# A change to a kernel

A Trainium2 kernel in Tile. Each change is traced through the code before it is run; then its result is given, and at the end why.

## The inputs

From the reference program:

~~~python
D_MODEL = 1024
BATCH = 1
SEQ = 512
DEPTH = 2
GRID_W = 64
CTX_LEN = 256
HEAD_DIM = 64
NA_HEADS = 6
NA_DIM = NA_HEADS * HEAD_DIM
NA_ROWS = 8
NA_COLS = 16
NA_QBLOCK = 16
NA_KSPAN = 32
HG_HEADS = 6
HG_DK = 64
HG_DV = 64
HG_DIM = HG_HEADS * HG_DV
HG_CHUNK = 64
CONV_DIM = 256
CONV_WIDTH = 3
MIX_DIM = NA_DIM + HG_DIM + CONV_DIM
N_EXPERTS = 16
EXPERT_DIM = 512
EC_CAPACITY_FACTOR = 2
ROPE_BASE = 10000.0
NORM_EPS = 1e-6
N_MOD = 6
N_A_LAYERS = DEPTH // 2
N_B_LAYERS = DEPTH - N_A_LAYERS
A_HEADS = D_MODEL // (2 * HEAD_DIM)
A_VDIM = 2 * HEAD_DIM
A_QK_WIDTH = A_HEADS * 2 * HEAD_DIM
A_V_WIDTH = A_HEADS * A_VDIM
B_HEADS = D_MODEL // HEAD_DIM
B_WIDTH = B_HEADS * HEAD_DIM
FFN_HIDDEN = 256 * ((8 * D_MODEL // 3 + 255) // 256)
BLOCK_Q = 128
NUM_BUCKETS = 32
MAX_DISTANCE = 128
N_MOD_2 = 9
EPS = 1e-6
_drawn_inputs = setup_inputs
def setup_inputs(seed=0):
    out = dict(first_inputs(seed))
    for name, value in second_inputs(seed + 1).items():
        if name != "x":
            out[name + "_2"] = value
    return out
def setup_inputs(seed=0):
    import zlib
    import numpy as np
    out = dict(_drawn_inputs(seed))
    spreads = {}
    factors = {'na_q_norm': 8.0,
     'na_k_norm': 8.0,
     'na_rpb': 6.395,
     'hg_norm': 3.269,
     'norm_g_2': 7.381,
     'a_lambda_2': 37.638,
     'a_subln_g_2': 25.517,
     'kv_ada_b_2': 7.976,
     'kv_norm_g_2': 8.0,
     'final_g_2': 8.079}
    for name, (base, spread) in spreads.items():
        noise = np.random.default_rng([zlib.crc32(name.encode()), seed]).standard_normal(out[name].shape)
        drawn = base * np.exp(spread * noise) if base else spread * noise
        out[name] = jnp.asarray(drawn.astype(out[name].dtype))
    for name, factor in factors.items():
        out[name] = (out[name] * factor).astype(out[name].dtype)
    return out
~~~

## The kernel

This version passes the check below. Parts that the changes do not touch are left out, as marked.

~~~python
import math
from itertools import cycle
from contextlib import ExitStack, contextmanager
import numpy as np
import concourse.bass as bass
import concourse.tile as tile
from concourse import mybir
F32 = mybir.dt.float32
F32R = mybir.dt.float32r
I32 = mybir.dt.int32
BF16 = mybir.dt.bfloat16
AF = mybir.ActivationFunctionType
OP = mybir.AluOpType
AX = mybir.AxisListType
D, T, TC, KD = 1024, 512, 256, 8
TA = T + TC
# ... lines 17 to 46 left out
    def tile(self, shape, dtype, tag, name=None, bufs=None):
        return self.pool.tile(list(shape), dtype, tag=tag, name=name or tag, bufs=bufs or self.bufs[tag])
class Net:
    def __init__(self, tc, es, a, out):
# ... lines 51 to 53 left out
        self.thread, self.turns = ("f", "small"), None
        self.cp = es.enter_context(tc.tile_pool(name="cp", bufs=1))
        self.sp = es.enter_context(tc.tile_pool(name="sp", bufs=1))
        self.rp = es.enter_context(tc.tile_pool(name="rp", bufs=2))
        self.gp = es.enter_context(tc.tile_pool(name="gp", bufs=2))
        self.ap = Slots(es.enter_context(tc.tile_pool(name="ap", bufs=1)), {"h": 16, "x": 8})
        self.block1_pools = es.enter_context(ExitStack())
# ... lines 61 to 71 left out
    def psum(self, name, ps):
        if not ps:
            yield
            return
        with self.tc.tile_pool(name=name + "ps", bufs=1, space=bass.MemoryType.PSUM, reuse_waits="tile") as p:
            old, self.pp = getattr(self, "pp", None), Slots(p, ps)
            yield
            self.pp = old
    def later(self, by=LATER):
        return self.tc.high_priority(offset=-by)
    def bank(self, tag=None):
        if tag is None:
            tag = next(self.turns) if self.turns else self.thread[0]
        return self.pp.tile([128, 512], F32, tag)
    @contextmanager
    def on(self, psum, small):
        old, self.thread = self.thread, (psum, small)
        yield
        self.thread = old
    def tmp(self, tag, n=T, dtype=F32, name=None):
        pool = self.tp if tag in self.tp.bufs else self.ac if tag == "c" else self.ap
        return pool.tile([128, n], dtype, tag, name)
    def raw(self, src):
        t = self.rp.tile([128, 2048], F32, tag="raw", name="raw")
        n = src.shape[-1]
        self.nc.sync.dma_start(t[:, :n], src)
        return t[:, :n]
    def const(self, name, shape, src=None):
        t = self.cp.tile(list(shape), F32, name=name)
        if src is not None:
            self.nc.sync.dma_start(t, src)
        return t
    def small(self, w=8):
        tag = self.thread[1]
        return self.sp.tile([128, 16], F32, tag=tag, name=tag, bufs={"small": 20, "hsmall": 10}[tag])[:, :w]
# ... lines 107 to 109 left out
    def consts(self):
        nc, a = self.nc, self.a
        self.vecs = self.const("vecs", (128, NVEC), a["vecs"])
        self.ident = self.const("ident", (128, 128), a["ident"])
# ... lines 114 to 118 left out
    def cond(self, name):
        cb = self.gp.tile([128, D], F32, tag="cb", name="cb", bufs=2)
        src = self.a[name]
        def load():
            self.paced(self.nc.gpsimd.dma_start(cb, bass.AP(tensor=src.tensor, offset=src.offset, ap=[[0, 128], [1, D]])), True)
# ... lines 124 to 126 left out
    def gemv(self, wT, tiles, targets):
        nc = self.nc
        before = None
        for t in list(tiles) + [None]:
# ... lines 131 to 133 left out
            if before is not None:
                for cb, dst, bias in targets:
                    at = dst[:, before[1]:before[1] + 1]
                    w = self.junk.shape[-1]
                    part = self.sp.tile([128, 2], F32, tag="part", name="part", bufs=4)
                    for j in range(D // w):
                        js = slice(w * j, w * j + w)
                        self.paced(nc.vector.scalar_tensor_tensor(self.junk, before[0][:, js], 1.0, cb[:, js], op0=OP.mult,
                                                                  op1=OP.mult, accum_out=part[:, j:j + 1] if w < D else at))
                    if w < D:
                        nc.vector.tensor_add(at, part[:, 0:1], part[:, 1:2])
            if t is None:
                for cb, dst, bias in targets:
                    lo, hi = tiles[0], tiles[-1] + 1
                    nc.vector.tensor_add(dst[:, lo:hi], dst[:, lo:hi], bias[:, lo:hi])
            before = g, t
            yield
    def paced(self, ins, wait=False):
# ... lines 152 to 154 left out
    def fill(self, n):
        self.due += n
        while self.due >= 1 and self.background:
# ... lines 158 to 160 left out
            except StopIteration:
                self.background.pop(0)
# ... lines 163 to 166 left out
    def first_mods(self):
# ... lines 168 to 172 left out
        p, row = self.bank(), self.tmp("row")
# ... lines 174 to 180 left out
        nc.scalar.activation(row, p, AF.Copy)
        b = self.bank()
        for k in range(4):
            nc.tensor.transpose(b[:, 128 * k:128 * k + 128], row[:, 128 * k:128 * k + 128], self.ident)
        bv = b.rearrange("p (k j r e) -> p e r j k", k=4, j=4, e=2)
        for e, n in enumerate(("lat", "ctx")):
            nc.vector.tensor_add(self.mods[n, 0][:, :16].rearrange("p (j k) -> p j k", k=4), bv[:, e, 0],
                                 self.vec("b_mod0", 0, 16).rearrange("p (j k) -> p j k", k=4))
    def split(self, src, nk):
        hi, lo = [], []
        for k0 in range(0, nk, 4):
            n = min(4, nk - k0)
            wh, wl = (self.wsplit.tile([128, 4, 128], F32R, tag=n, name=n) for n in ("wh", "wl"))
            self.split_act(src[:, k0:k0 + n], wh[:, :n], wl[:, :n])
# ... lines 195 to 197 left out
    def split_act(self, src, hi, lo):
        self.nc.scalar.activation(hi, src, AF.Copy)
        self.nc.vector.tensor_tensor(lo, src, hi.bitcast(F32), op=OP.subtract)
    def mm3(self, out, w, h, ks, first=True, last=True):
        nc = self.nc
        (wh, wl), (hh, hl) = w, h
        ks = list(ks)
        for k in ks:
            nc.tensor.matmul(out, wh[k], hh[k], start=(first and k == ks[0]), stop=False)
            nc.tensor.matmul(out, wh[k], hl[k], start=False, stop=False)
            self.last = nc.tensor.matmul(out, wl[k], hh[k], start=False, stop=(last and k == ks[-1]))
# ... lines 209 to 228 left out
    def newton(self, y, v):
        nc = self.nc
        w = v.shape[-1]
        nc.vector.tensor_scalar(y.bitcast(I32), v.bitcast(I32), -0.5, 1597463007.0, op0=OP.mult, op1=OP.add)
        t = self.small(w)
        for _ in range(3):
            nc.vector.tensor_mul(t, y, y)
            nc.vector.scalar_tensor_tensor(t, t, -0.5, v, op0=OP.mult, op1=OP.mult)
            nc.vector.scalar_tensor_tensor(y, t, 1.5, y, op0=OP.add, op1=OP.mult)
    def inv_rms(self, st, tag=None, paced=False, cs=slice(None)):
        nc = self.nc
        acc = st["acc"][:, cs]
        nt = acc.shape[-1] // 128
        p = self.bank(tag)
        for j, s in enumerate((acc, st["last"])):
            for i in range(nt):
                t = nc.tensor.matmul(p[:, i:i + 1], s[:, i * 128:(i + 1) * 128], self.ones,
                                     start=(j == 0 and i == 0), stop=(j == 1 and i == nt - 1), skip_group_check=True)
                if paced:
                    self.paced(t)
        v, y = self.small(nt), self.small(nt)
        nc.vector.tensor_scalar(v, p[:, :nt], 1.0 / D, EPS, op0=OP.mult, op1=OP.add)
        self.newton(y, v)
        return y
    def spread(self, y, paced=False):
        nt = y.shape[-1]
        r = self.bank()[:, :nt * 128]
        for i in range(nt):
            t = self.nc.tensor.transpose(r[:, i * 128:(i + 1) * 128], y[:, i:i + 1].to_broadcast([128, 128]), self.ident)
# ... lines 258 to 265 left out
    def normed(self, x, r, A, B, split=True, pool=None, tag=None):
# ... lines 267 to 270 left out
        for k in range(KD):
            if split:
# ... lines 273 to 275 left out
                nc.scalar.activation(hi, d, AF.Identity, bias=B[:, k:k + 1])
                nc.vector.scalar_tensor_tensor(lo, d, B[:, k:k + 1], hi.bitcast(F32), op0=OP.add, op1=OP.subtract)
                hl.append(lo)
            else:
                hi = pool.tile([128, n], F32, tag)
                nc.vector.scalar_tensor_tensor(hi, x[k], A[:, k:k + 1], r, op0=OP.mult, op1=OP.mult)
                nc.scalar.activation(hi, hi, AF.Identity, bias=B[:, k:k + 1])
            hh.append(hi)
# ... lines 284 to 287 left out
    def normed_half(self, h, r, A, B, cs):
        nc = self.nc
        for k, (hi, lo) in enumerate(zip(*h)):
            d = self.tmp("t")[:, :T // 2]
            nc.vector.scalar_tensor_tensor(d, self.x[k][:, cs], A[:, k:k + 1], r, op0=OP.mult, op1=OP.mult)
            nc.scalar.activation(hi[:, cs], d, AF.Identity, bias=B[:, k:k + 1])
            nc.vector.scalar_tensor_tensor(lo[:, cs], d, B[:, k:k + 1], hi[:, cs].bitcast(F32), op0=OP.add,
# ... lines 295 to 302 left out
    def mod_scale(self, w, sc):
        t = self.cp.tile([128, KD], F32, name=f"ms{self.n}")
        self.n += 1
        self.nc.vector.scalar_tensor_tensor(t, sc, 1.0, w, op0=OP.add, op1=OP.mult)
        return t
    def residual(self, x, k, p, gate, st, cs=None):
        xs, p = (x[k][:, cs], p[:, cs]) if cs else (x[k], p)
        self.nc.vector.scalar_tensor_tensor(xs, p, gate[:, k:k + 1], xs, op0=OP.mult, op1=OP.add)
        if st is not None:
            self.sq_add(st, xs, k, cs)
    def by_halves(self, tiles, h, ks, done=None):
        ks = list(ks)
        for cs in HALVES:
            hs = [{k: t[k][:, cs] for k in ks} for t in h]
            for f, ws, b in tiles:
                self.mm3(b[:, cs], ws, hs, ks)
                if done:
                    done(f, b, cs)
            if done:
                done(None, None, cs)
    def transposed(self, dst, src, n, tag=None):
        nc = self.nc
        p = self.bank(tag)
        for j in range(n):
            nc.tensor.transpose(p[:, j * 128:(j + 1) * 128], src[:, j * 128:(j + 1) * 128], self.ident)
        nc.scalar.activation(dst, p[:, :n * 128].rearrange("p (j m) -> p j m", m=128), AF.Copy)
    def split_mix(self, mix):
        hh, hl = [None] * KD, [None] * KD
        for k in range(KD):
            hh[k], hl[k] = self.ap.tile([128, T], F32R, "h"), self.ap.tile([128, T], F32R, "h")
            self.split_act(mix[k], hh[k], hl[k])
        return hh, hl
    def project(self, w, nf, h, evac, ks=range(KD), tags="m", head=""):
        first = []
        for f2 in range(nf // 2):
            r = self.raw(w[f2]).rearrange("p (e k m) -> p e k m", e=2, k=8)
            for e in range(2):
                f = 2 * f2 + e
                ws = self.split(r[:, e], 8)
                if f < len(head):
                    first.append((f, ws, self.bank(head[f])))
                    if f < len(head) - 1:
                        continue
                    self.by_halves(first, h, ks)
# ... lines 347 to 350 left out
                else:
                    b = self.bank(tags[f % len(tags)])
                    self.mm3(b, ws, h, ks)
# ... lines 354 to 363 left out
    def lower_bounds(self):
        nc = self.nc
        self.lb = {}
        for dr in range(2):
# ... lines 368 to 374 left out
            nc.scalar.activation(sp, sp, AF.Exp, scale=-1.0)
            nc.scalar.activation(sp, sp, AF.Ln, bias=1.0)
            nc.vector.scalar_tensor_tensor(A, d, 0.0, sp, op0=OP.max, op1=OP.add)
# ... lines 378 to 405 left out
    def mix_in(self, l, h, hc, na, hg, cv, mix, mixc, need):
        nc = self.nc
        w = self.a[f"w_in{l}"]
        for f2 in range(15):
            raw = self.raw(w[f2]).rearrange("p (e k m) -> p e k m", e=2, k=8)
            for e in range(2):
                n, p = ORDER[2 * f2 + e]
                ctx = need or n in ("nk", "nv", "hf", "hb", "hi")
                with self.later(-LATER - 400 if l + f2 + e == 0 else -1000):
                    ws = self.split(raw[:, e], 8)
                b, bc = self.bank("m"), self.bank("m")[:, :TC] if ctx else None
                for ks in (range(4), range(4, 8)):
                    for o, v in ((b, h), (bc, hc)):
                        if o is not None:
                            self.mm3(o, ws, v, ks, ks[0] == 0, ks[-1] == 7)
                if n[0] == "n":
                    for key, s in (("l", b), ("c", bc)):
                        if s is not None:
                            t = na[p][n, key] = self.tmp("ev" if key == "l" else "evc", s.shape[-1])
                            nc.scalar.activation(t, s, AF.Copy)
                elif n[0] == "c":
                    self.conv(l, n, p, b, bc, cv[p], mix, mixc)
                else:
# ... lines 429 to 434 left out
                    for s, sl in ((bc, slice(0, TC)), (b, slice(TC, TA))):
# ... lines 436 to 439 left out
                        else:
                            nc.scalar.activation(t[:, sl], s, AF.Copy, scale=0.125 if n == "hq" else 1.0)
                self.fill(self.rate)
                yield
    def head_rstd(self, segs, n, tag="nt"):
        nc = self.nc
        nt = [s.shape[-1] // 128 for s in segs]
        p = self.bank()
        j = 0
        for s, m in zip(segs, nt):
# ... lines 450 to 454 left out
        v, y = self.small(2 * j), self.small(2 * j)
        nc.vector.tensor_scalar(v, p[:, :2 * j], 1.0 / n, EPS, op0=OP.mult, op1=OP.add)
        self.newton(y, v)
        out, j = [], 0
        for m in nt:
# ... lines 460 to 463 left out
            for i in range(m):
                nc.tensor.transpose(b[:, i * 128:(i + 1) * 128], yb[:, i * 128:(i + 1) * 128], self.ident)
            j += m
            out.append(b)
        return out
    def na_prepare(self, l, p, d, need):
        nc = self.nc
        for n in ("nq", "nk"):
            w = self.vec(f"na_{n[1]}_norm{l}")
            if n == "nq":
                w8 = self.small(1)
# ... lines 475 to 478 left out
            for s, rb in zip(segs, rs):
                if s.shape[-1] == TC:
                    d[n, "o"] = s
                nc.vector.scalar_tensor_tensor(s, s, w, rb, op0=OP.mult, op1=OP.mult)
                if s.shape[-1] == TC:
# ... lines 484 to 486 left out
                u = self.tmp("nt")
                nc.vector.tensor_mul(u, pr, self.sin)
                nc.vector.tensor_mul(s, s, self.cos)
                if n == "nq":
# ... lines 491 to 498 left out
        for g in range(2):
            t = self.tmp("nt")
            for q in range(2):
                k0 = KSTART[2 * g + q]
                nc.scalar.activation(t[:, 256 * q:256 * q + 256].rearrange("p (r c) -> p r c", c=32),
                                     bv[:, :, k0:k0 + 32], AF.Copy)
            v = self.tmp("nv").rearrange("p (q m) -> p q m", q=4)
            self.transposed(v, t, 4)
            d["v"].append(v)
        d["vc"] = self.tmp("nvc", TC).rearrange("p (q m) -> p q m", q=2)
# ... lines 509 to 517 left out
    def na_bias(self, nb, e, v):
        s = nb[:, e, 8 * v:8 * v + 249]
        view = bass.AP(tensor=s.tensor, offset=s.offset + 7 * 31 + 31, ap=[s.ap[0], [-31, 8], [-1, 32]])
        t = self.tp.tile([128, 8, 32], F32, "bias")
        self.nc.vector.tensor_tensor(t, view, self.namask[:, v].unsqueeze(1).to_broadcast([128, 8, 32]), op=OP.add)
        return t
    def na_attention(self, l, p, d, mix, mixc, need):
        nc = self.nc
        q = d["nq"]
        k = d["nk"].rearrange("p (r c) -> p r c", c=64)
        nb = self.na_bias_load(l, p)
        bias, P = {}, {}
        m = mix[p] = self.ap.tile([128, T], F32, "x", "mix")
        mv = m.rearrange("p (r j c) -> p j r c", r=8, j=4)
        def scores(j):
            v = (0, 1, 1, 2)[j]
            S = [self.bank(), self.bank()]
            for e in range(2):
                if (e, v) not in bias:
                    bias[e, v] = self.na_bias(nb, e, v)
            for part in range(2):
# ... lines 539 to 558 stand in the diff
                t = self.tmp("nt").rearrange("p (c m) -> p c m", c=4)
                self.transposed(t, P[j, e], 4)
                pt.append(t)
            po = self.bank()[:, :128]
            for c in range(4):
                for e in range(2):
                    es = slice(64 * e, 64 * e + 64)
                    vt = d["v"][j // 2][:, 2 * (j % 2) + c, es] if c < 2 else d["vc"][:, c - 2, es]
                    nc.tensor.matmul(po[es], vt, pt[e][:, c], start=(c == 0), stop=(c == 3), skip_group_check=True)
            nc.scalar.activation(mv[:, j], po.rearrange("p (r c) -> p r c", r=8), AF.Copy)
        for j in range(5):
            if j < 4:
                scores(j)
            if j:
                values(j - 1)
        if need:
            self.ctx_attention(p, d, mixc)
    def ctx_attention(self, p, d, mixc):
        nc = self.nc
        P = {}
# ... lines 579 to 594 stand in the diff
            for e in range(2):
                t = self.tmp("nt", TC).rearrange("p (c m) -> p c m", c=2)
                self.transposed(t, P[i, e], 2)
                pt.append(t)
            po = self.bank()[:, :128]
            for c in range(2):
                for e in range(2):
                    es = slice(64 * e, 64 * e + 64)
                    nc.tensor.matmul(po[es], d["vc"][:, c, es], pt[e][:, c], start=(c == 0), stop=(c == 1),
                                     skip_group_check=True)
            nc.scalar.activation(m[:, qs], po, AF.Copy)
        scores(0)
        scores(1)
        values(0)
        values(1)
    def conv(self, l, n, p, b, bc, d, mix, mixc):
        nc = self.nc
        o, _ = VEC[f"conv_w{l}"]
        for key, s in (("l", b), ("c", bc)):
# ... lines 614 to 616 left out
            if n == "cc":
                d[key] = self.tmp("ev" if key == "l" else "kt", m)
                nc.scalar.activation(d[key], s, AF.Copy)
            elif n == "cu":
# ... lines 621 to 625 left out
                nc.vector.scalar_tensor_tensor(y[:, 1:], z[:, :m - 1], w[0], y[:, 1:], op0=OP.mult, op1=OP.add)
                nc.vector.scalar_tensor_tensor(y[:, :m - 1], z[:, 1:], w[2], y[:, :m - 1], op0=OP.mult, op1=OP.add)
# ... lines 628 to 631 left out
    def hg_gates(self, l, p, S):
        nc = self.nc
        z, c = S[:, 0::3], S[:, 1:3]
        ls = self.tmp("ls", 2 * TA).rearrange("p (s t) -> p s t", s=2)
        nc.scalar.activation(ls, z, AF.Abs)
        nc.scalar.activation(ls, ls, AF.Exp, scale=-1.0)
        nc.scalar.activation(ls, ls, AF.Ln, bias=1.0)
        nc.vector.scalar_tensor_tensor(ls, z, 0.0, ls, op0=OP.min, op1=OP.subtract)
        nc.vector.tensor_sub(z, ls, z)
        if l:
            for dr in range(2):
                A, C, CA = self.lb[dr]
                nc.scalar.activation(c[:, dr], ls[:, dr], AF.Abs, bias=CA[:, p:p + 1])
            nc.scalar.activation(c, c, AF.Exp, scale=-1.0)
            nc.scalar.activation(c, c, AF.Ln, bias=1.0)
            for dr in range(2):
                A, C, CA = self.lb[dr]
                nc.vector.tensor_scalar(ls[:, dr], ls[:, dr], C[:, p:p + 1], A[:, p:p + 1], op0=OP.add, op1=OP.max)
            nc.vector.tensor_add(ls, ls, c)
        for dr in range(2):
            for i in range(6):
                cs = slice(128 * i, 128 * i + 128)
                nc.vector.tensor_tensor_scan(c[:, dr, cs], self.ones.to_broadcast([128, 128]), ls[:, dr, cs], 0.0,
                                             OP.mult, OP.add)
        tot = self.small(12).rearrange("p (s c) -> p s c", s=2)
        nc.vector.tensor_copy(tot, c[:, :, 127::128])
        nc.vector.tensor_sub(c[:, 1], c[:, 1], ls[:, 1])
        if l:
            for dr in range(2):
                C = self.lb[dr][1][:, p:p + 1]
                nc.scalar.activation(ls[:, dr], z[:, dr], AF.Exp, bias=C)
            C = [self.lb[dr][1][:, p:p + 1] for dr in range(2)]
            nc.vector.scalar_tensor_tensor(S[:, 0], S[:, 0], C[0], S[:, 1], op0=OP.add, op1=OP.subtract, reverse1=True)
            nc.vector.scalar_tensor_tensor(S[:, 3], S[:, 3], C[1], S[:, 2], op0=OP.add, op1=OP.add)
        else:
            nc.scalar.activation(ls, z, AF.Exp)
            nc.vector.tensor_sub(S[:, 0], S[:, 1], S[:, 0])
            nc.vector.tensor_add(S[:, 3], S[:, 2], S[:, 3])
        nc.vector.tensor_add(ls[:, 0], ls[:, 0], ls[:, 1])
        return tot, ls[:, 0]
    def hgrn(self, l, p, d, mix, mixc, need):
        nc = self.nc
        S, q = d["z"], d["hq"]
        tot, ks = self.hg_gates(l, p, S)
        m = mix[3 + p] = self.ap.tile([128, T], F32, "x", "mix")
        o = [None, m[:, :256], m[:, 256:]]
        segs, gs = [m], [d["hg"][:, TC:]]
        if need:
            o[0] = mixc[3 + p] = self.ac.tile([128, TC], F32, "c", "mixc")
            segs, gs = [m, o[0]], [d["hg"][:, TC:], d["hg"][:, :TC]]
        dk = self.small(12).rearrange("p (s c) -> p s c", s=2)
        nc.scalar.activation(dk, tot, AF.Exp)
        vt = self.tmp("hvt", TA).rearrange("p (c m) -> p c m", c=6)
        self.transposed(vt[:, :2], d["hi"][:, :TC], 2)
        self.transposed(vt[:, 2:], d["hi"][:, TC:], 4)
        kv = self.tmp("kv", 2 * TA).rearrange("p (s c m) -> p s c m", s=2, c=6)
        nc.gpsimd.memset(kv, 0.0)
        for g in range(3):
            self.hg_sums(g, S, tot, vt, kv)
        orders = ((0, 1, 2, 3, 4, 5), (1, 0, 5, 4, 3, 2))
        for dr in range(2):
            od = orders[dr]
            for i in range(1, 5):
                nc.vector.scalar_tensor_tensor(kv[:, dr, od[i]], kv[:, dr, od[i - 1]], dk[:, dr, od[i]:od[i] + 1],
                                               kv[:, dr, od[i]], op0=OP.mult, op1=OP.add)
        for g in range(0 if need else 1, 3):
            sl = slice(256 * g, 256 * g + 256)
            qt = self.tmp("t1").rearrange("p (s t) -> p s t", s=2)
            nc.scalar.activation(qt[:, 0], S[:, 1, sl], AF.Exp)
            self.hg_rest(qt[:, 1], tot[:, 1], S[:, 2], g)
            nc.vector.tensor_tensor(qt, qt, q[:, sl].unsqueeze(1).to_broadcast([128, 2, 256]), op=OP.mult)
            sc = self.hg_scores(g, q, S, ks)
# ... lines 704 to 713 left out
            for i in range(2):
                for e in range(2):
                    es, cs = slice(64 * e, 64 * e + 64), slice(128 * i, 128 * i + 128)
                    nc.tensor.matmul(po[es, cs], vt[:, 2 * g + i, es], sc[:, e, i], start=False, stop=False,
                                     skip_group_check=True)
            nc.scalar.activation(o[g], po, AF.Copy)
# ... lines 720 to 722 left out
    def hg_rest(self, dst, tot, c, g):
        for i in range(2):
            n = 2 * g + i
            self.nc.scalar.activation(dst[:, 128 * i:128 * i + 128], c[:, 128 * n:128 * n + 128], AF.Exp, scale=-1.0,
                                      bias=tot[:, n:n + 1])
    def hg_sums(self, g, S, tot, vt, kv):
# ... lines 729 to 732 left out
        self.hg_rest(ke[:, 0], tot[:, 0], S[:, 0], g)
        nc.scalar.activation(ke[:, 1], S[:, 3, sl], AF.Exp)
        for dr in range(2):
            for i in range(2):
                nc.tensor.transpose(pk[:, (2 * dr + i) * 128:(2 * dr + i + 1) * 128], ke[:, dr, i * 128:(i + 1) * 128],
                                    self.ident)
        kt = self.tmp("kt").rearrange("p (c m) -> p c m", c=4)
        nc.scalar.activation(kt, pk.rearrange("p (c m) -> p c m", c=4), AF.Copy)
        pv = self.bank()
        for dr in range(2):
            for i in range(2):
                for e in range(2):
                    es = slice(64 * e, 64 * e + 64)
                    nc.tensor.matmul(pv[es, (2 * dr + i) * 64:(2 * dr + i + 1) * 64], kt[:, 2 * dr + i, es],
                                     vt[:, 2 * g + i, es], start=True, stop=True)
        pv = pv[:, :256].rearrange("p (s c m) -> p s c m", s=2, c=2)
        for e in range(2):
            es = slice(64 * e, 64 * e + 64)
            nc.vector.tensor_copy(kv[es, :, 2 * g:2 * g + 2, es], pv[es])
    def hg_scores(self, g, q, S, ks):
# ... lines 753 to 757 left out
        for lv, b in enumerate((64, 32, 16, 8, 4, 2, 1)):
# ... lines 759 to 762 left out
            nc.vector.tensor_tensor(at(x, b, 256), at(S, 3 * TA + g0 + b, -2 * TA), at(S, r + TA, -TA - 1, 0),
                                    op=OP.subtract)
            nc.vector.tensor_tensor(at(x, 0, 256), at(S, r - 1, TA + 1, 0), at(S, g0, 2 * TA), op=OP.subtract)
            nc.scalar.activation(x, x, AF.Exp)
            nc.vector.tensor_mul(x[:, 1], x[:, 1], q[:, g0:g0 + 256])
            for i, e, es in pairs:
                for u in range(0, 128, max(32, min(128, 2 * b))):
# ... lines 770 to 772 left out
                    nc.tensor.matmul(out, x[es, 0, ws], x[es, 1, ws], start=True, stop=True)
        for i, e, es in pairs:
            for u in range(0, 128, 32):
                ws = slice(g0 + 128 * i + u, g0 + 128 * i + u + 32)
                nc.tensor.matmul(fine[e][u:u + 32, i, 5], ks[es, ws], q[es, ws], start=True, stop=True)
        t = self.tmp("sc").rearrange("p (e i m) -> p e i m", i=2, e=2)
        dg = self.tmp("dg", 128).rearrange("p (e i m) -> p e i m", i=2, e=2)
        for e in range(2):
            nc.scalar.activation(t[:, e], R[e], AF.Copy)
            f = self.tmp("kt", 384).rearrange("p (i l t) -> p i l t", i=2, t=32)
            nc.vector.tensor_tensor(f, fine[e], self.finemask.unsqueeze(1).to_broadcast([128, 2, 6, 32]), op=OP.mult)
            nc.vector.tensor_reduce(dg[:, e], f.rearrange("p i l t -> p i t l"), axis=AX.X, op=OP.add)
# ... lines 785 to 788 left out
    def mix_out(self, l, mix, mixc):
# ... lines 790 to 795 left out
        for f in range(8):
# ... lines 797 to 802 left out
            if f == 4 and l == 0:
                cx = self.load_x(a["ctxT"], TC, paced=True)
# ... lines 805 to 808 left out
        for f in range(8):
            b = self.bank("m")[:, :TC]
# ... lines 811 to 816 left out
    def load_x(self, src, n, ks=range(KD), queue=None, paced=False):
# ... lines 818 to 833 left out
    def slab(self, src, first=None):
# ... lines 835 to 850 left out
    def route_part(self, r, k):
        nc, x = self.nc, r["x"][k]
        nt = x.shape[-1] // 128
# ... lines 854 to 860 left out
        self.transposed(t, x, nt, tag=r["tag"])
        nc.sync.dma_start(r["scr"].rearrange("(i p) (k m) -> k p i m", p=128, m=128)[k], t)
    def route(self, r):
        nc = self.nc
        n, cap, p, tag, local = r["x"][0].shape[-1], r["cap"], r["p"], r["tag"], r["local"]
        nt, ne = n // 128, 128 // cap
# ... lines 867 to 875 left out
        mx, sm = self.small(nt), self.small(nt)
        bc = lambda t: t.unsqueeze(2).to_broadcast([128, nt, 16])
        nc.vector.tensor_reduce(mx, aff, axis=AX.X, op=OP.max)
        nc.vector.tensor_tensor(aff, aff, bc(mx), op=OP.subtract)
        nc.scalar.activation(aff, aff, AF.Exp)
        nc.vector.tensor_reduce(sm, aff, axis=AX.X, op=OP.add)
        nc.vector.reciprocal(mx, sm)
        nc.vector.tensor_tensor(aff, aff, bc(mx), op=OP.mult)
        pt = self.bank(tag)[:16, :n]
        for i in range(nt):
            nc.tensor.transpose(pt[:, i * 128:(i + 1) * 128], aff[:, i], self.ident)
        wk, cum, one = (self.tmp("t" if n == T else "c", n)[:16] for _ in range(3))
# ... lines 888 to 903 left out
        one = self.slots[cap].rearrange("p (e c) -> p e c", e=ne)
# ... lines 905 to 944 left out
                        nc.tensor.matmul(p[:, j * 128:(j + 1) * 128], u["row"][:, k * 128:(k + 1) * 128], dg,
                                         start=True, stop=True)
# ... lines 947 to 984 left out
        before = None
# ... lines 986 to 1024 left out
    def expert_mm(self, u, out, xg, w, start, stop):
        cap = u["cap"]
        for e in range(128 // cap):
            es, c = slice(e * cap, (e + 1) * cap), 0
# ... lines 1029 to 1032 left out
    def ffn(self, i, h, gate, st, after, head=""):
# ... lines 1034 to 1199 left out
    def diff_consts(self):
# ... lines 1201 to 1204 left out
        for e in range(2):
            nc.vector.scalar_tensor_tensor(self.junk[:, :64], lp[:, 128 * e:128 * e + 64], 1.0,
                                           lp[:, 128 * e + 64:128 * e + 128], op0=OP.mult, op1=OP.mult,
                                           accum_out=lv[:, e:e + 1])
# ... lines 1209 to 1216 left out
    def diff_attention(self, h, gate, st, after):
# ... lines 1218 to 1237 left out
        mix, o, w, bias = ([], []), {}, {}, {}
# ... lines 1239 to 1259 left out
    def diff_scores(self, i, q, k, bias, nlam):
        nc = self.nc
        n = 128 * (i + 1)
        qs = slice(128 * i, n)
        e, sm, banks = [], self.small(8), []
# ... lines 1265 to 1276 left out
        nc.vector.tensor_mul(sm[:, 7:8], sm[:, 7:8], nlam)
        nc.vector.tensor_scalar(e[1][:, :n], e[1][:, :n], sm[:, 7:8], None, op0=OP.mult)
        nc.vector.scalar_tensor_tensor(e[0][:, :n], e[0][:, :n], sm[:, 6:7], e[1][:, :n], op0=OP.mult, op1=OP.add)
        return e[0]
    def diff_values(self, i, w, vt, o):
# ... lines 1282 to 1287 left out
        nc.scalar.activation(o, b[:, :128], AF.Copy)
    def sub_norm(self, o):
# ... lines 1290 to 1294 left out
        ss, fl, r = self.small(4), self.small(4), self.small(4)
        nc.vector.tensor_reduce(ss, t, axis=AX.X, op=OP.add)
        nc.vector.tensor_scalar(fl, ss, 2.0 ** 112, 2.0 ** -8, op0=OP.is_lt, op1=OP.mult)
        nc.vector.tensor_scalar(ss, ss, 1.0 / 128.0, EPS * 2.0 ** -16, op0=OP.mult, op1=OP.add)
# ... lines 1299 to 1301 left out
    def sub_norm_out(self, o, mix, g8):
        nc, b = self.nc, self.bank()
        for i in range(4):
            nc.tensor.transpose(b[:, i * 128:(i + 1) * 128], o[:, i], self.ident)
        hi, lo = self.tmp("mix", T, F32R), self.tmp("mix", T, F32R)
        nc.scalar.activation(hi, b, AF.Copy, scale=g8)
        nc.vector.scalar_tensor_tensor(lo, b, g8, hi.bitcast(F32), op0=OP.mult, op1=OP.subtract)
        mix[0].append(hi)
        mix[1].append(lo)
    def out_project(self, w, mix, gate, st, after, last):
        self.mark("o_proj")
        tiles = []
        for f2 in range(4):
            r = self.raw(w[f2]).rearrange("p (e k m) -> p e k m", e=2, k=8)
            for e in range(2):
                ws, b = self.split(r[:, e], 8), self.bank("ms"[e])
                f = 2 * f2 + e
                tiles.append((f, ws, b))
# ... lines 1320 to 1330 left out
    def gates(self, h):
# ... lines 1332 to 1342 left out
        z, F, one = (self.tmp("t")[:16] for _ in range(3))
        nc.vector.tensor_scalar(z, fb[:16], self.vec("fgate_b")[:16], None, op0=OP.add)
        nc.scalar.activation(F, z, AF.Abs)
        nc.scalar.activation(F, F, AF.Exp, scale=-1.0)
        nc.scalar.activation(F, F, AF.Ln, bias=1.0)
        nc.vector.scalar_tensor_tensor(z, z, 0.0, F, op0=OP.min, op1=OP.subtract)
        nc.vector.memset(one, 1.0)
        nc.vector.tensor_tensor_scan(F, one, z, 0.0, OP.mult, OP.add)
# ... lines 1351 to 1353 left out
        for i in range(4):
            nc.tensor.transpose(b[:, i * 16:(i + 1) * 16], F[:, i * 128:(i + 1) * 128], self.ident[:16, :16])
        nc.vector.tensor_copy(self.Fq, b[:, :64].rearrange("p (i h) -> p i h", i=4))
    def shared_kv(self, h, kp, norms):
        nc, a = self.nc, self.a
        ks, vs = [], []
        def evac(f, b):
            if f < 8:
                t = kp.tile([128, T], F32, "k")
                nc.scalar.activation(t, b, AF.Copy)
                ks.append(t)
                return
            t = self.tmp("t")
            nc.scalar.activation(t, b, AF.Copy)
            p = self.bank()
            for j in range(4):
                nc.tensor.transpose(p[:, j * 128:(j + 1) * 128], t[:, j * 128:(j + 1) * 128], self.ident)
            vs.append([])
            for u in range(2):
                v = kp.tile([128, 2, 128], F32, "v")
                nc.scalar.activation(v, p[:, 256 * u:256 * u + 256].rearrange("p (j m) -> p j m", m=128), AF.Copy)
                vs[-1].append(v)
        for f, _ in enumerate(self.project(a["kv"], 16, h, evac, tags="ms", head="mfs")):
# ... lines 1377 to 1379 left out
        return ks, vs
    def forgetting(self, h, k, v, gate, st, after):
        nc, a, x = self.nc, self.a, self.x
        q = []
        def evac(f, b):
            q.append(self.tmp("q"))
            nc.scalar.activation(q[f], b, AF.Copy, scale=0.125)
        cols = self.project(a["b_q"], 8, h, evac, head="msm")
        mask = self.causal
        mix, fk, P, po = ([], []), {}, {}, {}
        def scores(p, i):
            n, qs = 128 * (i + 1), slice(128 * i, 128 * (i + 1))
            banks = []
            for e in range(2):
                es = slice(64 * e, 64 * e + 64)
                b = self.bank()
                nc.tensor.matmul(b[:, :n], q[p][es, qs], k[p][es, :n], start=True, stop=True)
                banks.append(b)
            for e, b in enumerate(banks):
                hd = 2 * p + e
                t, sm = self.tmp("e"), self.small(4)
                nc.vector.scalar_tensor_tensor(t[:, :n], fk[p, e][:, :n], self.Fq[:, i, hd:hd + 1], b[:, :n],
                                               op0=OP.subtract, op1=OP.subtract, reverse1=True)
                nc.vector.tensor_tensor_reduce(t[:, :n], t[:, :n], mask[:, 384 - 128 * i:512], 1.0, -3.0e38,
                                               OP.add, OP.max, sm[:, 0:1])
                nc.vector.tensor_scalar(sm[:, 1:2], sm[:, 0:1], -1.0, None, op0=OP.mult)
                nc.scalar.activation(t[:, :n], t[:, :n], AF.Exp, bias=sm[:, 1:2], accum_out=sm[:, 2:3])
                nc.vector.reciprocal(sm[:, 3:4], sm[:, 2:3])
                nc.vector.tensor_scalar(t[:, :n], t[:, :n], sm[:, 3:4], None, op0=OP.mult)
                P[p, i, e] = t
        def values(p, i):
            if i == 3:
                po[p] = self.bank()
            qs = slice(128 * i, 128 * (i + 1))
            pt = []
            for e in range(2):
                t = self.tmp("w").rearrange("p (j m) -> p j m", j=4)
                self.transposed(t[:, :i + 1], P.pop((p, i, e)), i + 1)
                pt.append(t)
            for j in range(i + 1):
                for e in range(2):
                    es = slice(64 * e, 64 * e + 64)
                    nc.tensor.matmul(po[p][es, qs], v[p][j // 2][:, j % 2, es], pt[e][:, j],
# ... lines 1423 to 1425 left out
        def out(p):
            hi, lo = self.tmp("mix", T, F32R), self.tmp("mix", T, F32R)
            self.split_act(po[p], hi, lo)
            mix[0].append(hi)
            mix[1].append(lo)
# ... lines 1431 to 1449 left out
    def run(self):
# ... lines 1451 to 1460 left out
        with self.phase("start", {"t": 3, "acc": 1, "accc": 1, "cs": 1, "cv": 1, "row": 1, "slab": 8}, {"m": 3, "f": 5}):
            x, cx = self.load_x(a["xT"], T), self.load_x(a["ctxT"], TC)
# ... lines 1463 to 1473 left out
            h, hc = self.norm1(0, "lat", x, r), self.norm1(0, "ctx", cx, rc)
        jobs = {"rest0": self.gemv(a["modT0"], range(16, 48), [to("lat", 0), to("ctx", 0)]),
                "first1": self.gemv(a["modT1"], range(16), [to("lat", 1), to("ctx", 1)])}
        self.background, self.rate = [load_c, load_ctx, *jobs.values()], 1.5
        for l in range(2):
            if l:
                cb_2, load_2 = self.cond("c_2")
                ada = lambda key, w, b, tiles: self.gemv(a[w], tiles, [(cb_2, mm[key], self.vec(b, 0, a[w].shape[0]))])
                self.rate = 2
                self.background = [self.gemv(a["modT1"], range(16, 48), [to("lat", 1)]), load_2,
                                   ada(("ada", 0), "adaT0", "ada_b0", range(24))]
            with self.phase(f"mix{l}", {"ev": 3, "evc": 3, "nq": 1, "nv": 2, "nvc": 1,
                                        "ne": 4, "nt": 3, "nb": 1, "bias": 2, "hz": 1, "hq": 1, "hg": 1, "hi": 1,
                                        "hvt": 1, "ls": 1, "kv": 1, "t1": 2, "hx": 2, "sc": 1, "dg": 1,
                                        "kt": 2}, {"m": 2, "f": 2, "s": 4}):
                mix, mixc = self.mixers(l, h, hc)
                self.drain(*self.background)
            with self.phase(f"moe{l}", {"t": 5, "acc": 1, "accc": 1, "row": 3, "xg": 6, "eh": 3, "one": 3,
                                        "ohf": 3, "ohr": 2, "raw2": 3} if l == 0 else
                            {"t": 5, "acc": 1, "row": 2, "xg": 4, "eh": 2, "one": 2, "ohf": 3, "raw2": 5}, {}):
                self.nslab = 0
                with self.psum(f"route{l}", {"m": 2, "f": 3, "r": 3}):
                    self.mark(f"mix_out{l}")
                    x, cx, sets = self.mix_out(l, mix, mixc)
                with self.psum(f"quads{l}", {"m": 6, "f": 2}):
                    self.moe(l, sets)
                    if l == 0:
                        for k in range(KD):
                            nc.sync.dma_start(a["scratch_x"][k], x[k])
# ... lines 1503 to 1514 left out
for _p in range(3):
    ORDER += [(n, _p) for n in ("hq", "hf", "hb", "hi", "hg", "nq", "nk", "nv")]
ORDER += [(n, _p) for _p in range(2) for n in ("cc", "cu", "cb")]
COLUMN = {"nq": 0, "nk": 3, "nv": 6, "hq": 9, "hf": 12, "hb": 15, "hi": 18, "hg": 21, "cb": 24, "cc": 26, "cu": 28}
# ... lines 1519 to 1547 left out
def shape_consts():
# ... lines 1549 to 1564 left out
    ang = np.concatenate([ar, ar, ac, ac], axis=1)
# ... lines 1566 to 1569 left out
    for v, j in enumerate((0, 1, 3)):
# ... lines 1571 to 1577 left out
    for lv, b in enumerate((16, 8, 4, 2, 1)):
        same = s // (2 * b) == q // (2 * b)
# ... lines 1580 to 1592 left out
SCRATCH = {"scratch_x": (8, 128, T), "scratch_h": (T, D), "scratch_c": (TC, D), "scratch_rows": (8, 640), "scratch_F": (16, T)}
def pack(i):
    c = np.ascontiguousarray
    o = {"vecs": packed_vecs(i), "ident": np.eye(128, dtype=np.float32)}
# ... lines 1597 to 1600 left out
    o["ctxT"] = c(i["ctx"][0].T).reshape(8, 128, TC)
# ... lines 1602 to 1620 left out
    for nf in CHUNKS:
        parts.append(w[:, k0:k0 + nf].transpose(0, 3, 2, 4, 1, 5).reshape(4, -1))
        k0 += nf
    o["ffn_out"] = c(np.concatenate(parts, axis=1))
# ... lines 1625 to 1633 left out
def kernel(**inputs):
# ... lines 1635 to 1641 left out
    with tile.TileContext(nc) as tc, ExitStack() as es:
        net = Net(tc, es, a, out)
# ... lines 1644 to 1647 left out
~~~

## The check

Each version is built for the chip and then run in the instruction-level simulator with its race detector on. The run must end, and the outputs must be finite and agree with the reference within bounds. A version can fail by a data race, a semaphore race, a deadlock, NaN or inf, wrong values, a read of memory that it has not written, or a refusal by the build. The simulator fills memory that was never written with NaN and refuses most reads of bytes that still belong to an earlier tile. Tile gives a tile its slot at its first write; tiles of one tag take their slots in the order in which the code first writes them, while other ready work may be reordered; a deadlock over slots is found when the kernel is built.

## Change 1, to the kernel above

~~~diff
--- before.py
+++ after.py
@@ -539,20 +539,23 @@
                 for e in range(2):
                     es = slice(64 * e, 64 * e + 64)
                     ks = d["nk", "o"][es] if part else k[es, :, KSTART[j]:KSTART[j] + 32]
-                    nc.tensor.matmul(S[e][:, 256 * part:256 * part + 256], q[es, 128 * j:128 * j + 128], ks,
+                    nc.tensor.matmul(S[part][:, 256 * e:256 * e + 256], q[es, 128 * j:128 * j + 128], ks,
                                      start=True, stop=True)
+            sm = self.small(16).rearrange("p (n e) -> p n e", e=2)
+            nc.vector.tensor_reduce(sm[:, 1], S[1].rearrange("p (e m) -> p e m", e=2), axis=AX.X, op=OP.max)
             for e in range(2):
-                b, sm, t = S[e], self.small(8), self.tmp("ne")
-                nc.vector.tensor_tensor_reduce(t[:, :256], b[:, :256], bias[e, v].rearrange("p a b -> p (a b)"), 1.0,
-                                               -3.0e38, OP.add, OP.max, sm[:, 0:1])
-                nc.vector.tensor_reduce(sm[:, 1:2], b[:, 256:], axis=AX.X, op=OP.max)
-                nc.vector.tensor_scalar(sm[:, 2:3], sm[:, 0:1], sm[:, 1:2], -1.0, op0=OP.max, op1=OP.mult)
-                nc.scalar.activation(t[:, :256], t[:, :256], AF.Exp, bias=sm[:, 2:3], accum_out=sm[:, 3:4])
-                nc.scalar.activation(t[:, 256:], b[:, 256:], AF.Exp, bias=sm[:, 2:3], accum_out=sm[:, 4:5])
-                nc.vector.tensor_add(sm[:, 5:6], sm[:, 3:4], sm[:, 4:5])
-                nc.vector.reciprocal(sm[:, 6:7], sm[:, 5:6])
-                nc.vector.tensor_scalar(t, t, sm[:, 6:7], None, op0=OP.mult)
+                b, t = [x[:, 256 * e:256 * e + 256] for x in S], self.tmp("ne")
+                nc.vector.tensor_tensor_reduce(t[:, :256], b[0], bias[e, v].rearrange("p a b -> p (a b)"), 1.0,
+                                               -3.0e38, OP.add, OP.max, sm[:, 0, e:e + 1])
+                nc.vector.tensor_scalar(sm[:, 2, e:e + 1], sm[:, 0, e:e + 1], sm[:, 1, e:e + 1], -1.0, op0=OP.max,
+                                        op1=OP.mult)
+                nc.scalar.activation(t[:, :256], t[:, :256], AF.Exp, bias=sm[:, 2, e:e + 1], accum_out=sm[:, 3, e:e + 1])
+                nc.scalar.activation(t[:, 256:], b[1], AF.Exp, bias=sm[:, 2, e:e + 1], accum_out=sm[:, 4, e:e + 1])
                 P[j, e] = t
+            nc.vector.tensor_add(sm[:, 5], sm[:, 3], sm[:, 4])
+            nc.vector.reciprocal(sm[:, 6], sm[:, 5])
+            for e in range(2):
+                nc.vector.tensor_scalar(P[j, e], P[j, e], sm[:, 6, e:e + 1], None, op0=OP.mult)
         def values(j):
             pt = []
             for e in range(2):
@@ -579,16 +582,17 @@
         m = mixc[p] = self.ac.tile([128, TC], F32, "c", "mixc")
         def scores(i):
             qs = slice(128 * i, 128 * i + 128)
+            b, sm = self.bank().rearrange("p (e m) -> p e m", e=2), self.small(6).rearrange("p (n e) -> p n e", e=2)
             for e in range(2):
                 es = slice(64 * e, 64 * e + 64)
-                b = self.bank()[:, :TC]
-                nc.tensor.matmul(b, d["nq", "o"][es, qs], d["nk", "o"][es], start=True, stop=True)
-                t, sm = self.tmp("ne", TC), self.small(4)
-                nc.vector.tensor_reduce(sm[:, 0:1], b, axis=AX.X, op=OP.max, negate=True)
-                nc.scalar.activation(t, b, AF.Exp, bias=sm[:, 0:1], accum_out=sm[:, 1:2])
-                nc.vector.reciprocal(sm[:, 2:3], sm[:, 1:2])
-                nc.vector.tensor_scalar(t, t, sm[:, 2:3], None, op0=OP.mult)
-                P[i, e] = t
+                nc.tensor.matmul(b[:, e], d["nq", "o"][es, qs], d["nk", "o"][es], start=True, stop=True)
+            nc.vector.tensor_reduce(sm[:, 0], b, axis=AX.X, op=OP.max, negate=True)
+            for e in range(2):
+                t = P[i, e] = self.tmp("ne", TC)
+                nc.scalar.activation(t, b[:, e], AF.Exp, bias=sm[:, 0, e:e + 1], accum_out=sm[:, 1, e:e + 1])
+            nc.vector.reciprocal(sm[:, 2], sm[:, 1])
+            for e in range(2):
+                nc.vector.tensor_scalar(P[i, e], P[i, e], sm[:, 2, e:e + 1], None, op0=OP.mult)
         def values(i):
             qs = slice(128 * i, 128 * i + 128)
             pt = []
~~~

### Trace

1. The diff, hunk by hunk.
- Hunk 1a, `na_attention.scores`: the matmul output moves from `S[e][:, 256*part:...]` to `S[part][:, 256*e:...]`. It uses the same two banks from `self.bank()`, each [128, 512] fp32.
- Hunk 1b: one `small(16)` per `j`, viewed as [128, 8, 2], replaces two `small(8)`. One `tensor_reduce` over `S[1]` viewed as [128, 2, 256] replaces two. `tensor_add` and `reciprocal` are batched over both heads, and the scaling of `P[j, e]` (tag "ne") moves after the loop.
- Hunk 2, `ctx_attention.scores`: one bank viewed as [128, 2, 256] replaces two banks cut to `[:, :TC]`. One `small(6)` is viewed as [128, 3, 2]. The reduce and the reciprocal are batched, and the "ne" tiles are allocated after both matmuls.

2. The `small` views. `small` returns `tile([128, 16])[:, :w]`, so `w = 16` fits exactly. With "p (n e) -> p n e" and e=2, `sm[:, n, e]` is column `2n+e`. The highest used is `sm[:, 6]`, columns 12 and 13. In hunk 2, `sm[:, 2]` is columns 4 and 5 of 6. Both are in bounds.

3. Writers before readers in hunk 1b.
- `sm[:, 1]` (columns 2, 3) is written by the new `tensor_reduce` before the loop.
- `sm[:, 0, e]` is written by `tensor_tensor_reduce`, and `sm[:, 2, e]` by `tensor_scalar` from those two.
- `sm[:, 3, e]` and `sm[:, 4, e]` are written by the two `accum_out`s, for e = 0 and e = 1, before `tensor_add(sm[:, 5], sm[:, 3], sm[:, 4])` reads columns 6 to 9.
- `sm[:, 6]` is written by `reciprocal` before the final scaling.

No column is read unwritten. The same holds in hunk 2: columns 0, 1 come from the reduce, 2, 3 from the two `accum_out`s, and 4, 5 from `reciprocal`.

4. Values. For head e, `b[0]` is `S[0][:, 256e:256e+256]`, written by the trip (part 0, e), the neighbourhood scores. `b[1]` is the trip (part 1, e), the context scores. The reduce over the innermost axis of [128, 2, 256] gives head e's context maximum at `sm[:, 1, e]`. Bias, maximum, sum and scale pair up per head as before. In hunk 2, `negate=True` yields the negated maximum per head at `sm[:, 0, e]`, which is the bias that Exp needs. The arithmetic is unchanged.

5. Written-bits. Each matmul has `start=True, stop=True`. The trip (0, 1) clears the bits of all of `S[0]` after trip (0, 0) wrote columns 0 to 255. The Trainium skill, "PSUM — Partial Sum Buffer", states that such a start clears bits and leaves data in place. Nothing accumulates onto columns 0 to 255 afterwards, so head 0's scores stay readable. Each output is 256 fp32 columns, 1 KiB, inside one bank.

6. Slots of "ne". The phase gives `"ne": 4`. The loop runs `scores(j)` before `values(j - 1)`.
- j = 0 takes two tiles, and j = 1 takes two more, four live.
- `values(0)` transposes `P[0, 0]` and `P[0, 1]` and frees two, which j = 2 takes. j = 3 takes those freed by `values(1)`, and j = 4 only runs `values(3)`.

The deferred scaling needs both tiles of one `j` live together, and the count already holds two per `j`. In hunk 2, `scores(0)` and `scores(1)` take four tiles, all freed by `values(2)` and `values(3)` of the earlier loop. No slot cycle arises on "ne".

7. Slots of PSUM and `small`. `scores(j)` still takes two banks. `S[1]` is now read by the ScalarE Exp of both heads, and `S[0]` by both `tensor_tensor_reduce` calls. Those readers need only "ne", `sm` and "bias" tiles, none of which needs a further bank. Hunk 2 takes one bank per `i` instead of two, and both hunks take fewer `small` tiles. Later lines that set `self.turns` are left out. On the printed lines, pressure only falls.

8. Legality of the new operands. The reduces are VectorE reads of fp32 PSUM with an SBUF output. `tensor_tensor_reduce` has one PSUM input, `b[0]`, and one SBUF input. `tensor_scalar` takes a pointer scalar `sm[:, 1, e:e + 1]` of shape [128, 1]. No GpSimd or DMA access to PSUM is added. Nothing here breaks a rule of engine or memory.

9. Row tiles of the score matmuls. The operands are `q[es, ...]` and `ks` with `es = slice(64 * e, 64 * e + 64)`, so K = 64. The Trainium skill, "TensorE: Matmul & The Clock Gate", states that the row of the tile position follows the partition where the operands start in SBUF. It also states that matmuls in distinct row groups run concurrently, starting a few nanoseconds apart. So e = 0 is the row tile at 0 and e = 1 the row tile at 64. The stationary operand has 128 columns, so each output covers partitions 0 to 127, all four quadrants.

10. Banks per row tile, before and after, for j = 0.
- Before: (part 0, e 0) went to `S[0]`, (0, 1) to `S[1]`, (1, 0) to `S[0]`, (1, 1) to `S[1]`. Each bank received writes from one row tile only.
- After: (0, 0) writes `S[0]` columns 0 to 255 from row tile 0. The next instruction, (0, 1), writes `S[0]` columns 256 to 511 from row tile 64. Then (1, 0) and (1, 1) do the same in `S[1]`.

Can two consecutive matmuls from different row tiles write one bank and quadrant at once? "PSUM — Partial Sum Buffer" states that different row tiles may not access one bank at the same time, that software must synchronise them, and that disjoint columns do not help. It records the collision error at four or more fp32 columns, and these writes have 256.

11. What orders the pair? The two matmuls write disjoint columns and read no result of each other, so no data dependency links them. Between two TensorE instructions Tile gives queue order only. In-order start and in-order finish do not stop the two writes from overlapping in time. No line in the loop adds a wait between e = 0 and e = 1. The suspicion stands as an unordered pair of writes to one PSUM bank, repeated for j = 1, 2, 3 and every `p`.

12. Hunk 2 has the same pattern. `matmul(b[:, e], d["nq", "o"][es, qs], d["nk", "o"][es], ...)` now sends both row tiles into the single bank `b`, back to back, whenever `need` holds. The old code took a fresh `self.bank()` per `e`. The `po[es]` matmuls in `values` differ: their operands start at partition 0 with K = 128, and only the output quadrants change, so they are column tiles.

13. Weighing. Indices, first writes, values and slot counts all close. The bank conflict of steps 10 to 12 is present on every schedule, since nothing orders the pair, and it is first met at the first `scores(0)` of `na_attention`. A refusal over two groups in one bank is less likely, as each group opens and closes in one instruction. The forecast is a PSUM bank conflict reported as a data race.

Verdict before the run: it fails with a data race (chance of passing: 10 in 100).

### Result

The version failed with a data race.

~~~text
PsumBankConflict: PSUM bank conflict (core 0): PE WRITE(f_1811) and the earlier PE WRITE(f_1811) both use PSUM bank 7, partitions 0-31, and nothing orders them: the earlier instruction is PE instruction #939 and engine PE is only synchronized with PE instructions through #932. PSUM collision: two Tensor Engine matmuls from different row tiles (stationary operands at SBUF partitions 0 and 64, tiling mode 64x128) write the same PSUM bank quadrant (partitions 0-127 and 0-127) without ordering. The PE array runs different row tiles of one tiling mode concurrently; on trn2 this is NRT error 1004 (PSUM_COLLISION) at 4 or more fp32 columns per matmul and silently wrong sums at 1-2 columns.
Prior Instruction I-1817 :  PE Matmult wait:S[Activation_49]>=145 out=[dt.float32@f_1811_set:[[512, 128], [1, 256]]] in=[dt.float32@ev_1587_set:[[512, 64], [64, 8], [1, 32]], dt.float32@nq_1728_set:[[512, 64], [1, 128]]] start_tensor_calc=True stop_tensor_calc=True tile_size=(64, 128) tile_position=(0, 0) 
Current Instruction I-1818 :  PE Matmult out=[dt.float32@f_1811_set+256:[[512, 128], [1, 256]]] in=[dt.float32@ev_1587_set+32768:[[512, 64], [64, 8], [1, 32]], dt.float32@nq_1728_set+32768:[[512, 64], [1, 128]]] start_tensor_calc=True stop_tensor_calc=True tile_size=(64, 128) tile_position=(64, 0) 
~~~

## Trying a fix

Steps 10 to 12 found it. I-1817 and I-1818 are the e = 0 and e = 1 matmuls into `f_1811`, tile positions (0, 0) and (64, 0), the second at element 256. Each head needs its own bank, in `ctx_attention` too.

~~~diff
--- before.py
+++ after.py
@@ -540,10 +540,10 @@
                     es = slice(64 * e, 64 * e + 64)
                     ks = d["nk", "o"][es] if part else k[es, :, KSTART[j]:KSTART[j] + 32]
-                    nc.tensor.matmul(S[part][:, 256 * e:256 * e + 256], q[es, 128 * j:128 * j + 128], ks,
+                    nc.tensor.matmul(S[e][:, 256 * part:256 * part + 256], q[es, 128 * j:128 * j + 128], ks,
                                      start=True, stop=True)
             sm = self.small(16).rearrange("p (n e) -> p n e", e=2)
-            nc.vector.tensor_reduce(sm[:, 1], S[1].rearrange("p (e m) -> p e m", e=2), axis=AX.X, op=OP.max)
             for e in range(2):
-                b, t = [x[:, 256 * e:256 * e + 256] for x in S], self.tmp("ne")
+                b, t = (S[e][:, :256], S[e][:, 256:]), self.tmp("ne")
+                nc.vector.tensor_reduce(sm[:, 1, e:e + 1], b[1], axis=AX.X, op=OP.max)
                 nc.vector.tensor_tensor_reduce(t[:, :256], b[0], bias[e, v].rearrange("p a b -> p (a b)"), 1.0,
                                                -3.0e38, OP.add, OP.max, sm[:, 0, e:e + 1])
@@ -583,12 +583,12 @@
         def scores(i):
             qs = slice(128 * i, 128 * i + 128)
-            b, sm = self.bank().rearrange("p (e m) -> p e m", e=2), self.small(6).rearrange("p (n e) -> p n e", e=2)
+            sm = self.small(6).rearrange("p (n e) -> p n e", e=2)
             for e in range(2):
                 es = slice(64 * e, 64 * e + 64)
-                nc.tensor.matmul(b[:, e], d["nq", "o"][es, qs], d["nk", "o"][es], start=True, stop=True)
-            nc.vector.tensor_reduce(sm[:, 0], b, axis=AX.X, op=OP.max, negate=True)
-            for e in range(2):
+                b = self.bank()[:, :TC]
+                nc.tensor.matmul(b, d["nq", "o"][es, qs], d["nk", "o"][es], start=True, stop=True)
+                nc.vector.tensor_reduce(sm[:, 0, e:e + 1], b, axis=AX.X, op=OP.max, negate=True)
                 t = P[i, e] = self.tmp("ne", TC)
-                nc.scalar.activation(t, b[:, e], AF.Exp, bias=sm[:, 0, e:e + 1], accum_out=sm[:, 1, e:e + 1])
+                nc.scalar.activation(t, b, AF.Exp, bias=sm[:, 0, e:e + 1], accum_out=sm[:, 1, e:e + 1])
             nc.vector.reciprocal(sm[:, 2], sm[:, 1])
             for e in range(2):
~~~

Every score tile again receives writes from one row tile only, in both functions. The shared `sm` tile, batched sum and reciprocal, and deferred scaling stay. Bank use returns to two per call, the count of the passing kernel, and four "ne" tiles still hold two calls. The remaining risk is a slot cycle or a wrong column in the shared `sm`; the columns recount correctly and fewer `small` tiles are taken, so a pass is likely. Chance of passing: 93 in 100.

The patched version passed the check.

The run passes, so the fault in the message is gone; the patched version was not run on a chip. The patch cures it by giving each head's row tile its own bank. "Each head needs its own bank" is too strict, as an explicit wait would also serve. Given up are the batched maxima and the single bank per call in `ctx_attention`; the shared `sm`, sums, reciprocals and late scaling stay. The `ctx_attention` hunk was not tested alone.

## Why change 1 failed

The rule that decides the case comes from the Trainium skill, "PSUM — Partial Sum Buffer": different row tiles must not access one bank at once, and software must order them, disjoint columns or not. The simulator's message agrees with it, and these writes have 256 fp32 columns, so on a chip the pair can raise the collision error when the two writes overlap in time. In the passing kernel `S[e]`, and a fresh `self.bank()` per head in `ctx_attention`, gave each row tile its own bank.

The trace in hindsight. Steps 9 to 11 decided it and hold; step 10 named the exact pair of writes. The result agrees with the forecast of step 13: the build accepted the kernel and the simulator reported the conflict. The second place, in step 12, is not confirmed by a run, since the message names only the pair in `na_attention.scores` and the patched version mends both places at once. Step 7 left aside the left-out lines for `self.turns` and said so. The claims of steps 2, 3 and 6 gain some support, in the simulator only, from the patched version, which keeps the same `sm` views and `"ne": 4`, though its maxima are written per head.

To carry over. When a change re-indexes the PSUM output of matmuls whose operands are partition slices such as `q[es]`, list the bank per row tile: matmuls from different row tiles that may run at the same time and write the same quadrant need separate banks, or a wait or an explicit drain between them, even on disjoint columns.
